# A change to a kernel

A Trainium2 kernel in Tile for eight cores. Each change is traced through the code before it is run; then its result is given, and at the end why.

## The inputs

From the reference program:

~~~python
D_MODEL = 1024
BATCH = 1
SEQ = 512
DEPTH = 1
HEAD_DIM = 64
D_MIX = D_MODEL
D_MIX_A = D_MIX // 2
D_MIX_B = D_MIX - D_MIX_A
N_HEADS_A = D_MIX_A // HEAD_DIM
DIFF_QK_DIM = HEAD_DIM // 2
N_HEADS_B = D_MIX_B // HEAD_DIM
GQA_GROUP = 4
N_KV_B = N_HEADS_B // GQA_GROUP
D_FF = ((8 * D_MODEL // 3 + 127) // 128) * 128
GRID_W = 64
ROPE_THETA = 10000.0
ROPE_AXIS_DIM = HEAD_DIM // 2
N_BUCKETS = 32
MAX_DISTANCE = 128
Q_BLOCK = 128
EPS = 1e-6
COLS_QA = N_HEADS_A * 2 * DIFF_QK_DIM
COLS_KA = N_HEADS_A * 2 * DIFF_QK_DIM
COLS_VA = N_HEADS_A * HEAD_DIM
COLS_QB = N_HEADS_B * HEAD_DIM
COLS_KB = N_KV_B * HEAD_DIM
COLS_VB = N_KV_B * HEAD_DIM
D_IN_PROJ = COLS_QA + COLS_KA + COLS_VA + COLS_QB + COLS_KB + COLS_VB
kernel_name = "hybrid_diffattn_gqa_axialrope_macaron"
_first_inputs = setup_float32
_narrow_inputs = setup_float32
~~~

The reference program's inputs, by name, type and shape, before any split over the cores:

~~~text
x: bfloat16 [1, 512, 1024]
ffn1_norm: bfloat16 [1, 1024]
ffn1_w_gate: bfloat16 [1, 1024, 2816]
ffn1_w_up: bfloat16 [1, 1024, 2816]
ffn1_w_down: bfloat16 [1, 2816, 1024]
mix_norm: bfloat16 [1, 1024]
w_in: bfloat16 [1, 1024, 2304]
lambda_q1: bfloat16 [1, 32]
lambda_k1: bfloat16 [1, 32]
lambda_q2: bfloat16 [1, 32]
lambda_k2: bfloat16 [1, 32]
diff_subln: bfloat16 [1, 64]
q_norm: bfloat16 [1, 64]
k_norm: bfloat16 [1, 64]
rel_bias: bfloat16 [32, 8]
w_out: bfloat16 [1, 1024, 1024]
ffn2_norm: bfloat16 [1, 1024]
ffn2_w_gate: bfloat16 [1, 1024, 2816]
ffn2_w_up: bfloat16 [1, 1024, 2816]
ffn2_w_down: bfloat16 [1, 2816, 1024]
final_norm: bfloat16 [1024]
~~~

## The kernel

This version passes the check below.

~~~python
import math
from contextlib import ExitStack
import numpy as np
import ml_dtypes
import concourse.bass as bass
from concourse import mybir
F32 = mybir.dt.float32
BF = mybir.dt.bfloat16
HF = mybir.dt.float16
AF = mybir.ActivationFunctionType
OP = mybir.AluOpType
AX = mybir.AxisListType
EPS = 1e-6
def input_shard_spec():
    return {
        "x": (None, "core_a", None),
        "ffn1_w_gate": (None, None, ("core_b", "hbm")),
        "ffn1_w_up": (None, None, ("core_b", "hbm")),
        "ffn1_w_down": (None, ("core_b", "hbm"), None),
        "ffn2_w_gate": (None, None, ("core_b", "hbm")),
        "ffn2_w_up": (None, None, ("core_b", "hbm")),
        "ffn2_w_down": (None, ("core_b", "hbm"), None),
        "rel_bias": (None, ("core_a", "core_b", "hbm")),
    }
def _consts():
    bf, hf = ml_dtypes.bfloat16, np.float16
    c = {}
    ident = np.eye(128)
    blk = np.zeros((128, 128))
    blk[:64, :64] = 1
    blk[64:, 64:] = 1
    sel2 = np.zeros((128, 4, 128))
    for R in range(8):
        for q in range(16):
            for h in range(4):
                sel2[R * 16 + q, h, (R // 4) * 64 + q * 4 + h] = 1
    c["cb"] = np.concatenate([blk, ident[::-1]], axis=1).astype(bf)
    c["cs"] = sel2.reshape(128, 512).astype(bf)
    rot = np.zeros((128, 128))
    for i in range(0, 128, 2):
        rot[i + 1, i] = -1.0
        rot[i, i + 1] = 1.0
    pos = np.arange(512)
    inv = 10000.0 ** (-np.arange(0, 32, 2, dtype=np.float32) / 32)
    ang = np.concatenate([(pos // 64)[:, None] * inv, (pos % 64)[:, None] * inv], axis=1)
    ang = np.repeat(ang, 2, axis=1).T
    sel1 = np.zeros((128, 32))
    for R in range(8):
        for q in range(16):
            sel1[R * 16 + q, (R // 4) * 16 + q] = 1
    c["csel"] = sel1.astype(hf)
    c["cf"] = np.concatenate([rot, np.concatenate([np.cos(ang)] * 2), np.concatenate([np.sin(ang)] * 2)], axis=1).astype(hf)
    rel = 511 - np.arange(1024)
    n = np.abs(rel)
    nf = np.maximum(n, 1).astype(np.float32)
    large = 8 + (np.log(nf / np.float32(8)) / np.float32(math.log(16)) * np.float32(8)).astype(np.int32)
    large = np.minimum(large, 15)
    bk = np.where(rel > 0, 16, 0) + np.where(n < 8, n, large)
    c["coh"] = (bk[None, :] == np.arange(32)[:, None]).astype(bf)
    c["cpair"] = np.kron(np.eye(32), np.ones((4, 4))).astype(np.float32)
    return c
def kernel(tc, ins, outs):
    with tc.manual_schedule():
        _body(tc, ins, outs)
ORDER = """
pB x1g6 qk x1g4 x1g3 kz0 kz1 pV x1g1 qr x1g5 sqB t1 S00 vT S30 S01 M00 pssB x1g0 TP30 rB M01 x1g2 S21 x1g7 prot M30
pvt E00 S10 t2 TP21 DA30 vb TP31 M10 E01 TA30 t3 S20 E10 M21 S11 TA01 XA30 TA00 qkB DA21 TP20 M20 XA00 S31 XA01 kBT
TA21 DA20 M11 TA10 XA21 SB0 M31 TA20 E11 SB1 MB0 SB2 DA31 XA20 TQ0 TA11 MB1 DB0 XA10 SB3 TA31 MB2 XA11 AA2 DB1 AA0
XA31 MB3 TB0 DB2 AA1 O10 O12 AA3 EB0 RA0 DB3 RA2 TQ1 CA0 CA2 O13 TB1 OA0 O11 OA2 AB0 TQ2 RA1 EB1 QA2 TB2 CA1 RB0 rS2
OA1 TQ3 OB0 RA3 EB2 TB3 QA1 CA3 AB1 QA0 Y0 OA3 EB3 rS0 Y1 rS1 QA3 RB1 AB2 rA1 rS3 AB3 Y3 RB2 rA3 nA0 Y2 RB3 OB1 nA1
OT0 OB2 nA2 OB3 OT1 nA3 OX0 OX1 OT3 OT2 OX3 OX2
"""
def _body(tc, ins, outs):
    nc = tc.nc
    out = outs[0]
    V, A, T, G, SP = nc.vector, nc.scalar, nc.tensor, nc.gpsimd, nc.sync
    cst = _consts()
    with ExitStack() as es:
        wp = es.enter_context(tc.sbuf_pool(name="wp", bufs=1))
        sb = es.enter_context(tc.sbuf_pool(name="sb", bufs=1))
        wk = es.enter_context(tc.sbuf_pool(name="wk", bufs=4))
        ps = es.enter_context(tc.psum_pool(name="ps", bufs=1))
        def bank(shape, dtype=F32, name="bank"):
            return ps.tile(shape, dtype, tag="bank", bufs=6, name=name)
        def aux(shape, dtype=F32, name="aux"):
            return ps.tile(shape, dtype, tag="aux", bufs=2, name=name)
        def sync_dep(inst, on):
            tc.add_manual_dep(inst.ins, on.ins.name,
                              mybir.DependencyInfo(mybir.DependencyClass.Sync, mybir.DependencyReason.DATA), reason="pace")
        def const(name, dt, eng, after=None):
            arr = cst[name]
            d = nc.inline_tensor(arr, name=name)
            tl = sb.tile(list(arr.shape), dt, name=name)
            i = eng.dma_start(out=tl[:], in_=d[:])
            if after is not None:
                sync_dep(i, after)
            return tl
        A.preload_act_table_set("natural_log_exp_and_others")
        wz = sb.tile([128, 512], BF, name="wz")
        V.memset(wz[:], 0.0)
        grow = sb.tile([24, 128], BF, name="grow")
        G.dma_start(out=grow[0:8, :], in_=ins["ffn1_norm"][0].rearrange("(c p) -> c p", p=128))
        ident = sb.tile([128, 128], BF, name="ident")
        G.memset(ident[:], 0.0)
        G.affine_select(out=ident[:], in_=ident[:], compare_op=OP.not_equal, fill=1.0, base=0,
                        pattern=[[-1, 128]], channel_multiplier=1)
        rb = sb.tile([32, 1], BF, name="rb")
        G.dma_start(out=rb[:], in_=ins["rel_bias"][:, :])
        coh = const("coh", BF, G)
        G.dma_start(out=grow[8:16, :], in_=ins["mix_norm"][0].rearrange("(c p) -> c p", p=128))
        G.dma_start(out=grow[16:24, :], in_=ins["ffn2_norm"][0].rearrange("(c p) -> c p", p=128))
        xt = [sb.tile([128, 1024], BF, name=f"x{t}") for t in range(2)]
        SP.dma_start(out=xt[0][:], in_=ins["x"][0, 0:128, :])
        SP.dma_start(out=xt[1][:], in_=ins["x"][0, 128:256, :])
        wgu1 = wp.tile([128, 8, 1408], BF, name="wgu1", tag="wgu")
        def load_gu(dst, wg, wu, groups, first=None):
            for lo, hi in groups:
                r = slice(lo * 128, hi * 128)
                q = [SP.dma_start(out=dst[:, lo:hi, 0:704], in_=wg[0, r, :].rearrange("(c p) f -> p c f", p=128)),
                     SP.dma_start(out=dst[:, lo:hi, 768:1408], in_=wu[0, r, 0:640].rearrange("(c p) f -> p c f", p=128))]
                if hi == 8:
                    q.append(SP.dma_start(out=dst[:, :, 704:768], in_=wu[0, :, 640:704].rearrange("(c p) f -> p c f", p=128)))
                if first is not None:
                    for i in q:
                        sync_dep(i, first)
        def load_d(dst, wd):
            SP.dma_start(out=dst[:, 0:5, :], in_=wd[0, 0:640, :].rearrange("(b p) d -> p b d", p=128))
            SP.dma_start(out=dst[64:128, 5, :], in_=wd[0, 640:704, :])
        load_gu(wgu1, ins["ffn1_w_gate"], ins["ffn1_w_up"], ((0, 1), (1, 2), (2, 4), (4, 6), (6, 8)))
        ones = sb.tile([128, 128], BF, name="ones")
        G.memset(ones[:], 1.0)
        wd1 = wp.tile([128, 6, 1024], BF, name="wd1")
        G.memset(wd1[0:64, 5, :], 0.0)
        load_d(wd1, ins["ffn1_w_down"])
        sel1 = const("csel", HF, SP)[:]
        pid = SP.partition_id()
        kvo = SP.snap((pid // 4) * 64)
        ho = SP.snap(pid * 64)
        wi = wp.tile([128, 8, 384], BF, name="wi")
        w_in = ins["w_in"][0]
        for k, off in enumerate([ho, 512 + ho, 1536 + ho, 2048 + kvo, 1024 + ho, 2176 + kvo]):
            SP.dma_start(out=wi[:, :, k * 64:(k + 1) * 64],
                         in_=w_in[:, bass.ds(off, 64)].rearrange("(c p) f -> p c f", p=128))
        epst = sb.tile([128, 2], F32, name="epst")
        G.memset(epst[:, 0:1], EPS)
        G.memset(epst[:, 1:2], EPS / 16)
        ones32 = sb.tile([128, 128], F32, name="ones32")
        G.memset(ones32[:], 1.0)
        e0 = sb.tile([128, 1], F32, name="e0")
        G.memset(e0[:], 1.0 / 128)
        gsf = sb.tile([128, 1], F32, name="gsf")
        G.memset(gsf[64:128], 1.0)
        wd2 = wp.tile([128, 6, 1024], BF, name="wd2")
        G.memset(wd2[0:64, 5, :], 0.0)
        hT = sb.tile([128, 6, 256], HF, name="hT")
        G.memset(hT[0:64, 5, :], 0.0)
        h2 = sb.tile([128, 6, 256], BF, name="h2")
        G.memset(h2[0:64, 5, :], 0.0)
        lamv = sb.tile([128, 4, 32], BF, name="lamv")
        for k, nm in enumerate(["lambda_q1", "lambda_k1", "lambda_q2", "lambda_k2"]):
            G.dma_start(out=lamv[:, k, :], in_=ins[nm][0:1, :].broadcast_to([128, 32]))
        gqk = sb.tile([128, 1], BF, name="gqk")
        G.dma_start(out=gqk[0:64], in_=ins["q_norm"][0].rearrange("(p o) -> p o", o=1))
        G.dma_start(out=gqk[64:128], in_=ins["k_norm"][0].rearrange("(p o) -> p o", o=1))
        gsl = sb.tile([128, 1], BF, name="gsl")
        G.dma_start(out=gsl[0:64], in_=ins["diff_subln"][0].rearrange("(p o) -> p o", o=1))
        gf = sb.tile([128, 256], BF, name="gf")
        cb = const("cb", BF, SP)
        blk, flip = cb[:, 0:128], cb[:, 128:256]
        cf = const("cf", HF, SP)
        rot, cos, sin = cf[:, 0:128], cf[:, 128:640], cf[:, 640:1152]
        kz = [sb.tile([128, 512], HF, name=f"kz{m}") for m in range(3)]
        for m in range(3):
            G.memset(kz[m][:], 0.0)
        x2z = sb.tile([128, 8, 2, 32, 4], BF, name="x2z")
        G.memset(x2z[:], 0.0)
        vb = sb.tile([128, 4, 2, 65], BF, name="vb")
        G.memset(vb[:], 1.0)
        gqf = sb.tile([128, 1], F32, name="gqf")
        G.tensor_scalar(out=gqf[0:64], in0=gqk[0:64], scalar1=0.125, scalar2=None, op0=OP.mult)
        G.tensor_scalar(out=gqf[64:128], in0=gqk[64:128], scalar1=1.0, scalar2=None, op0=OP.mult)
        G.tensor_scalar(out=gsf[0:64], in0=gsl[0:64], scalar1=0.8, scalar2=None, op0=OP.mult)
        rotg = sb.tile([128, 128], HF, name="rotg")
        cosg = sb.tile([128, 512], HF, name="cosg")
        def lnexp(outt, ss, scale, eps=0):
            A.activation(out=outt, in_=ss, func=AF.Ln, bias=epst[0:ss.shape[0], eps:eps + 1], scale=scale)
            A.activation(out=outt, in_=outt, func=AF.Exp, scale=-0.5)
        def warm(n, name):
            pw = bank([128, 512], name=name)
            for _ in range(n):
                T.matmul(pw[:], lhsT=wz[:, 0:128], rhs=wz[:], start=True, stop=True, skip_group_check=True)
        warm(6, "pw0")
        ss0 = sb.tile([128, 2], F32, name="ss0")
        junk = sb.tile([128, 1024], BF, name="junk", tag="junk0")
        junkv = sb.tile([128, 1024], BF, name="junkv", tag="junk1")
        A.activation(out=junk[:], in_=xt[0][:], func=AF.Square, accum_out=ss0[:, 0:1])
        xnT = sb.tile([128, 8, 256], HF, name="xnT")
        gT = sb.tile([128, 3, 8], F32, name="gT")
        pT = [bank([128, 4, 256], BF, name=f"pT{k}") for k in range(2)]
        for c in range(8):
            T.transpose(pT[c // 4][:, c % 4, 0:128], xt[0][:, c * 128:(c + 1) * 128], ident[:])
        pg = aux([128, 8], BF, name="pg")
        T.transpose(pg[:], grow[0:8, :], ident[0:8, 0:8])
        g1f = sb.tile([128, 8], F32, name="g1f")
        V.tensor_scalar(out=g1f[:], in0=pg[:], scalar1=1.0 / 16, scalar2=None, op0=OP.mult)
        for c in range(8):
            T.transpose(pT[c // 4][:, c % 4, 128:256], xt[1][:, c * 128:(c + 1) * 128], ident[:])
        for c in range(8):
            if c >= 4:
                A.activation(out=xnT[:, c, :], in_=pT[c // 4][:, c % 4, :], func=AF.Copy, scale=g1f[:, c:c + 1])
            else:
                V.tensor_scalar(out=xnT[:, c, :], in0=pT[c // 4][:, c % 4, :], scalar1=g1f[:, c:c + 1], scalar2=None, op0=OP.mult)
        V.tensor_tensor_reduce(out=junkv[:], in0=xt[1][:], in1=xt[1][:], scale=1.0, scalar=0.0,
                               op0=OP.mult, op1=OP.add, accum_out=ss0[:, 1:2])
        r0 = sb.tile([128, 2], F32, name="r0")
        lnexp(r0[:], ss0[:], 1.0 / 1024)
        A.preload_act_table_set("silu_and_others")
        r16 = sb.tile([128, 2], F32, name="r16")
        V.tensor_scalar(out=r16[:], in0=r0[:], scalar1=16.0, scalar2=None, op0=OP.mult)
        dg = sb.tile([128, 2, 128], F32, name="dg")
        for t in range(2):
            V.tensor_scalar(out=dg[:, t, :], in0=ident[:], scalar1=r16[:, t:t + 1], scalar2=None, op0=OP.mult)
        r128 = sb.tile([128, 2], F32, name="r128")
        V.tensor_scalar(out=r128[:], in0=r0[:], scalar1=128.0, scalar2=None, op0=OP.mult)
        def gu(acc, w, rhs, b, c):
            o = acc[b][:] if b < 5 else acc[b][:]
            if b < 5:
                T.matmul(o[:, 0:256], lhsT=w[:, c, b * 128:(b + 1) * 128], rhs=rhs(c),
                         start=(c == 0), stop=(c == 7), skip_group_check=True)
                return T.matmul(o[:, 256:512], lhsT=w[:, c, 768 + b * 128:896 + b * 128], rhs=rhs(c),
                         start=False, stop=(c == 7), skip_group_check=True)
            else:
                T.matmul(o[:, 0:256], lhsT=w[:, c, 640:768], rhs=rhs(c),
                         start=(c == 0), stop=(c == 7), skip_group_check=True)
        def finish(acc, b, rbt, ht, hs):
            lo = 0 if b < 5 else 64
            n = 128 if b < 5 else 64
            tg = wk.tile([128, 256], F32, name="tg", tag="e0")
            V.tensor_tensor(out=tg[lo:128], in0=acc[b][0:n, 0:256], in1=rbt[0:n, :], op=OP.mult)
            s = wk.tile([128, 256], F32, name="sg", tag="e1")
            A.activation(out=s[lo:128], in_=tg[lo:128], func=AF.Silu)
            def second():
                u = acc[b][:, 256:512] if b < 5 else acc[b][64:128, 0:256]
                V.scalar_tensor_tensor(out=ht[lo:128, b, :], in0=s[lo:128], scalar=hs, in1=u, op0=OP.mult, op1=OP.mult)
            return second
        def swiglu(w, rhs, rbt, ht, hs, KO, M, mid, post=None):
            acc = [bank([128, 512], name=f"acc{b}") for b in range(6)]
            for c in range(KO):
                for b in range(5):
                    i = gu(acc, w, rhs, b, c)
                if c == M - 1:
                    mid()
            if post is not None:
                post(i)
            prev = None
            for b in range(6):
                for c in range(KO if b < 5 else 0, 8):
                    gu(acc, w, rhs, b, c)
                nxt = finish(acc, b, rbt, ht, hs)
                if prev is not None:
                    prev()
                prev = nxt
            prev()
        rb1 = sb.tile([128, 256], F32, name="rb1")
        gmx = sb.tile([128, 8, 1], F32, name="gmx")
        bvec = sb.tile([1, 1024], BF, name="bvec")
        bdram = nc.dram_tensor("bias_vec", [1024], BF)
        bw = sb.tile([128, 896], BF, name="bw")
        def mid1():
            pg = aux([128, 24], BF, name="pg")
            T.transpose(pg[:], grow[:], ident[0:24, 0:24])
            V.tensor_copy(out=gT[:].rearrange("p k c -> p (k c)"), in_=pg[:])
            V.tensor_scalar(out=gmx[:, :, 0], in0=gT[:, 1, :], scalar1=1.0 / 16, scalar2=None, op0=OP.mult)
            prb = aux([128, 256], name="prb")
            for t in range(2):
                T.matmul(prb[:, t * 128:(t + 1) * 128], lhsT=ones32[:], rhs=dg[:, t, :], start=True, stop=True, skip_group_check=True)
            V.tensor_copy(out=rb1[:], in_=prb[:])
            bias_vec()
        def bias_vec():
            pbs = [aux([1, 512], name="pb") for k in range(2)]
            for k in range(2):
                T.matmul(pbs[k][:], lhsT=rb[:], rhs=coh[:, k * 512:(k + 1) * 512], start=True, stop=True)
                A.activation(out=bvec[:, k * 512:(k + 1) * 512], in_=pbs[k][:], func=AF.Copy)
            SP.dma_start(out=bdram[:].rearrange("(o f) -> o f", o=1), in_=bvec[:])
            SP.dma_start(out=bw[:], in_=bass.AP(bdram, 0, [[1, 128], [1, 896]]))
        swiglu(wgu1, lambda c: xnT[:, c, :], rb1, hT, 0.25, 6, 3, mid1)
        A.preload_act_table_set("natural_log_exp_and_others")
        part1 = [[sb.tile([128, 512], HF, name=f"part1_{t}{d}", tag=f"part{t}{d}") for d in range(2)] for t in range(2)]
        rc1 = [[sb.tile([128, 512], HF, name=f"rc1_{t}{d}") for d in range(2)] for t in range(2)]
        hall = [[sb.tile([128, 8, 128], HF, name=f"hall{t}{k}") for k in range(2)] for t in range(2)]
        rall = [sb.tile([128, 8, 32], HF, name=f"rall{t}") for t in range(2)]
        oall = sb.tile([128, 8, 64], BF, name="oall")
        xall = [sb.tile([128, 8, 128], BF, name=f"xall{k}") for k in range(2)]
        rall2 = sb.tile([128, 8, 32], F32, name="rall2")
        part2 = [[sb.tile([128, 512], BF, name=f"part2_{t}{d}", tag=f"part{t}{d}") for d in range(2)] for t in range(2)]
        rc2 = [[sb.tile([128, 512], BF, name=f"rc2_{t}{d}") for d in range(2)] for t in range(2)]
        fall = [sb.tile([128, 8, 256], BF, name=f"fall{k}") for k in range(2)]
        flat = [rc1[t][d] for t in range(2) for d in range(2)] + hall[0] + hall[1] + rall + [oall] + xall + [rall2] + \
               [rc2[t][d] for t in range(2) for d in range(2)] + fall
        cc = es.enter_context(tc.collective(replica_groups=[list(range(8))], shared_outs=[x[:] for x in flat], sems=len(flat)))
        sem_of = {id(x): s for x, s in zip(flat, cc.sems)}
        def send(dst, src, **pat):
            s = sem_of[id(dst)]
            n = cc.remote_dma_broadcast_einops(dst[:], src, remote_sem=s, **pat)
            cc.wait_inc(s, n, acquire=[dst[:]])
        x1p = [bank([128, 8, 2, 16], name=f"x1p{t}") for t in range(2)]
        x1v = [x1p[t][:].rearrange("p c a q -> p c (a q)") for t in range(2)]
        hnT = sb.tile([128, 2, 8, 32], HF, name="hnT")
        sq1 = sb.tile([128, 2, 8, 32], BF, name="sq1")
        x1s = sb.tile([128, 8, 64], F32, name="x1s")
        r1 = sb.tile([128, 2, 32], HF, name="r1")
        r1f = sb.tile([128, 2, 32], F32, name="r1f")
        rnat = sb.tile([128, 512], HF, name="rnat")
        bt = sb.tile([128, 896], F32, name="bt")
        gate = []
        def down1(t, d, bs, pd):
            for b in bs:
                T.matmul(pd[:], lhsT=hT[:, b, t * 128:(t + 1) * 128], rhs=wd1[:, b, d * 512:(d + 1) * 512],
                         start=(b == 0), stop=(b == 5))
        def share1(t, d, pd):
            V.scalar_tensor_tensor(out=part1[t][d][:], in0=pd[:], scalar=r128[:, t:t + 1],
                                   in1=xt[t][:, d * 512:(d + 1) * 512], op0=OP.mult, op1=OP.add)
            send(rc1[t][d], part1[t][d][:], rearrange="R (S q) f -> S (R q) f")
        def gather_x1(t):
            for c in range(8):
                T.matmul(x1p[t][:, c, :, :], lhsT=rc1[t][c // 4][:, (c % 4) * 128:(c % 4 + 1) * 128], rhs=sel1, start=True, stop=True, skip_group_check=True)
            for k in range(2):
                ck = slice(4 * k, 4 * k + 4)
                V.tensor_tensor(out=hnT[:, t, ck], in0=x1v[t][:, ck], in1=gmx[:, ck].broadcast_to([128, 4, 32]), op=OP.mult)
                send(hall[t][k], hnT[:, t, ck].rearrange("p c f -> p (c f)"), repeat="R p f -> S p R f")
            A.activation(out=sq1[:, t], in_=x1v[t], func=AF.Square, scale=1.0 / 16)
        def norm_x1(t):
            pss = aux([128, 32], name="pss1")
            for c in range(8):
                gate.append(T.matmul(pss[:], lhsT=ones, rhs=sq1[:, t, c, :], start=(c == 0), stop=(c == 7)))
            A.activation(out=r1f[:, t], in_=pss[:], func=AF.Ln, bias=epst[:, 1:2], scale=1.0 / 1024)
            A.activation(out=r1[:, t], in_=r1f[:, t], func=AF.Exp, scale=-0.5)
            send(rall[t], r1[:, t], repeat="R p f -> S p R f")
            for a in range(2):
                A.activation(out=x1s[:, :, (2 * a + t) * 16:(2 * a + t + 1) * 16], in_=x1v[t][:, :, a * 16:(a + 1) * 16], func=AF.Copy, scale=0.25)
        def nat_r(t):
            for a in range(2):
                V.tensor_copy(out=rnat[:, (2 * a + t) * 128:(2 * a + t + 1) * 128].rearrange("p (r i) -> p r i", r=8),
                              in_=rall[t][:].rearrange("p r (a i) -> p a r i", a=2)[:, a])
        def proj(p, k, t):
            po = p[:].rearrange("p (a t r i) -> p t a r i", a=2, t=2, r=8)[:, t]
            for c in range(8):
                T.matmul(po, lhsT=wi[:, c, k * 128:(k + 1) * 128],
                         rhs=hall[t][c // 4][:].rearrange("p r (c a i) -> p c a r i", a=2, i=16)[:, c % 4],
                         start=(c == 0), stop=(c == 7), skip_group_check=True)
        for t, d in ((0, 0), (0, 1), (1, 0)):
            pd = bank([128, 512], name="pd1")
            down1(t, d, range(6), pd)
            share1(t, d, pd)
        for h in range(2):
            hs = slice(512 + h * 256, 768 + h * 256)
            pd = bank([128, 256], name="pd1h")
            for b in range(6):
                T.matmul(pd[:], lhsT=hT[:, b, 128:256], rhs=wd1[:, b, hs], start=(b == 0), stop=(b == 5))
            V.scalar_tensor_tensor(out=part1[1][1][:, h * 256:(h + 1) * 256], in0=pd[:], scalar=r128[:, 1:2],
                                   in1=xt[1][:, hs], op0=OP.mult, op1=OP.add)
            if h == 0:
                gather_x1(0)
        send(rc1[1][1], part1[1][1][:], rearrange="R (S q) f -> S (R q) f")
        norm_x1(0)
        lsum = sb.tile([128, 2], F32, name="lsum")
        ljunk = sb.tile([128, 32], F32, name="ljunk")
        for k in range(2):
            V.tensor_tensor_reduce(out=ljunk[:], in0=lamv[:, 2 * k, :], in1=lamv[:, 2 * k + 1, :], scale=1.0, scalar=0.0,
                                   op0=OP.mult, op1=OP.add, accum_out=lsum[:, k:k + 1])
        lexp = sb.tile([128, 2], F32, name="lexp")
        A.activation(out=lexp[:], in_=lsum[:], func=AF.Exp)
        nlam = sb.tile([128, 1], F32, name="nlam")
        V.tensor_tensor(out=nlam[:], in0=lexp[:, 1:2], in1=lexp[:, 0:1], op=OP.subtract)
        V.tensor_scalar(out=nlam[:], in0=nlam[:], scalar1=-0.2, scalar2=None, op0=OP.add)
        G.tensor_scalar(out=rotg[:], in0=rot, scalar1=gqf[:], scalar2=None, op0=OP.mult)
        G.tensor_scalar(out=cosg[:], in0=cos, scalar1=gqf[:], scalar2=None, op0=OP.mult)
        warm(2, "pw1")
        pA = bank([128, 512], name="pA")
        pV = bank([128, 512], name="pV")
        pB = bank([128, 512], name="pB")
        proj(pA, 0, 0)
        gather_x1(1)
        proj(pB, 1, 0)
        norm_x1(1)
        nat_r(0)
        for lo, hi in ((0, 4), (4, 7)):
            pb = aux([128, 512], name="pbt")
            for j in range(lo, hi):
                T.matmul(pb[:, (j - lo) * 128:(j - lo + 1) * 128], lhsT=bw[:, 768 - 128 * j:896 - 128 * j], rhs=flip,
                         start=True, stop=True, skip_group_check=True)
            A.activation(out=bt[:, lo * 128:hi * 128], in_=pb[:, 0:(hi - lo) * 128], func=AF.Copy)
        proj(pV, 2, 0)
        nat_r(1)
        proj(pA, 0, 1)
        wo = wp.tile([128, 8, 1024], BF, name="wo")
        for lo in (0, 64):
            i = SP.dma_start(out=wo[lo:lo + 64], in_=ins["w_out"][0, lo * 8:lo * 8 + 512, :].rearrange("(r p) d -> p r d", p=64))
            sync_dep(i, gate[-1])
        wgu2 = wp.tile([128, 8, 1408], BF, name="wgu2", tag="wgu")
        load_gu(wgu2, ins["ffn2_w_gate"], ins["ffn2_w_up"], ((0, 2), (2, 4), (4, 6), (6, 8)), gate[-1])
        sync_dep(SP.dma_start(out=wd2[:, 0:2, :], in_=ins["ffn2_w_down"][0, 0:256, :].rearrange("(b p) d -> p b d", p=128)), gate[-1])
        sync_dep(SP.dma_start(out=wd2[:, 2:4, :], in_=ins["ffn2_w_down"][0, 256:512, :].rearrange("(b p) d -> p b d", p=128)), gate[-1])
        x1g = sb.tile([128, 8, 64], F32, name="x1g")
        qk = sb.tile([128, 512], HF, name="qk")
        qr = sb.tile([128, 512], HF, name="qr")
        sqB = sb.tile([128, 512], BF, name="sqB")
        vT = sb.tile([128, 512], BF, name="vT")
        rB = sb.tile([128, 512], HF, name="rB")
        rBf = sb.tile([128, 512], F32, name="rBf", tag="junk0")
        t1 = sb.tile([128, 512], HF, name="t1")
        t2 = sb.tile([128, 512], HF, name="t2")
        t3 = sb.tile([128, 512], HF, name="t3")
        qkB = sb.tile([128, 512], HF, name="qkB")
        rz = sb.tile([128, 4, 3], F32, name="rz")
        c2 = sb.tile([128, 4], F32, name="c2")
        nm = sb.tile([128, 4, 3], F32, name="nm")
        oA = sb.tile([128, 4, 64], F32, name="oA")
        o1 = sb.tile([128, 4, 65], F32, name="o1")
        ez = sb.tile([128, 4], F32, name="ez")
        junkm = sb.tile([128, 512], BF, name="junkm", tag="junk1")
        osb = sb.tile([128, 4, 128], BF, name="osb")
        osend = sb.tile([128, 8, 4, 16], BF, name="osend")
        sqA = sb.tile([128, 64], BF, name="sqA")
        ssA = sb.tile([128, 4], F32, name="ssA")
        rA = sb.tile([128, 4], F32, name="rA")
        st = {}
        ops = {}
        def op(name, eng, dur, deps, alloc=(), free=()):
            def deco(f):
                ops[name] = f
                return f
            return deco
        @op("pB", "PE", 1.05, [])
        def _():
            proj(pB, 1, 1)
        @op("pV", "PE", 1.05, ["pB"])
        def _():
            proj(pV, 2, 1)
        @op("vT", "V", 0.6, ["pV"], free=("bank",))
        def _():
            V.tensor_tensor(out=vT[:], in0=pV[:], in1=rnat[:], op=OP.mult)
        @op("pvt", "PE", 0.25, ["vT"], alloc=("aux",))
        def _():
            st["pvt"] = aux([128, 4, 128], BF, name="pvt")
            for g in range(4):
                T.transpose(st["pvt"][:, g, :], vT[:, g * 128:(g + 1) * 128], ident[:])
        @op("vb", "A", 0.5, ["pvt"], free=("aux",))
        def _():
            A.activation(out=vb[:, :, :, 0:64], in_=st["pvt"][:].rearrange("p g (h v) -> p g h v", h=2), func=AF.Copy)
        @op("qk", "V", 0.6, [], free=("bank",))
        def _():
            V.scalar_tensor_tensor(out=qk[:], in0=pA[:], scalar=32 ** -0.25, in1=rnat[:], op0=OP.mult, op1=OP.mult)
        @op("kz0", "V", 0.2, ["qk"])
        def _():
            V.tensor_copy(out=kz[0][0:32, :], in_=qk[64:96, :])
        @op("kz1", "A", 0.52, ["qk"])
        def _():
            A.activation(out=kz[1][32:64, :], in_=qk[96:128, :], func=AF.Copy)
        @op("qr", "V", 0.6, ["pB"], free=("bank",))
        def _():
            V.tensor_tensor(out=qr[:], in0=pB[:], in1=rnat[:], op=OP.mult)
        @op("sqB", "A", 0.52, ["qr"])
        def _():
            A.activation(out=sqB[:], in_=qr[:], func=AF.Square)
        @op("t1", "G", 1.1, ["qr"])
        def _():
            G.tensor_tensor(out=t1[:], in0=qr[:], in1=cosg[:], op=OP.mult)
        @op("prot", "PE", 0.27, ["qr"], alloc=("bank",))
        def _():
            st["prot"] = bank([128, 512], name="prot")
            T.matmul(st["prot"][:], lhsT=rotg[:], rhs=qr[:], start=True, stop=True)
        @op("t2", "V", 0.6, ["prot"], free=("bank",))
        def _():
            V.tensor_tensor(out=t2[:], in0=st["prot"][:], in1=sin, op=OP.mult)
        @op("t3", "V", 0.335, ["t1", "t2"])
        def _():
            V.tensor_tensor(out=t3[:], in0=t1[:], in1=t2[:], op=OP.add)
        @op("pssB", "PE", 0.27, ["sqB"], alloc=("bank",))
        def _():
            st["pssB"] = bank([128, 512], name="pssB")
            T.matmul(st["pssB"][:], lhsT=blk, rhs=sqB[:], start=True, stop=True)
        @op("rB", "A", 1.1, ["pssB"], free=("bank",))
        def _():
            A.activation(out=rBf[:], in_=st["pssB"][:], func=AF.Ln, bias=epst[:, 0:1], scale=1.0 / 64)
            A.activation(out=rB[:], in_=rBf[:], func=AF.Exp, scale=-0.5)
        @op("qkB", "V", 0.335, ["t3", "rB"])
        def _():
            V.tensor_tensor(out=qkB[:], in0=t3[:], in1=rB[:], op=OP.mult)
        @op("kBT", "V", 0.2, ["qkB"])
        def _():
            V.tensor_copy(out=kz[2][0:64, :], in_=qkB[64:128, :])
        for c in range(8):
            @op(f"x1g{c}", "G", 0.41, [])
            def _(c=c):
                G.tensor_scalar(out=x1g[:, c, :], in0=x1s[:, c, :], scalar1=gT[:, 2, c:c + 1], scalar2=None, op0=OP.mult)
        FLIP = {(2, 0), (2, 1), (3, 0), (3, 1)}
        def av(pO, eT, rev, h):
            for kb in range(4):
                T.matmul(pO, lhsT=eT[:, 3 - kb if rev else kb, :], rhs=vb[:, kb, h, :], start=(kb == 0), stop=(kb == 3), skip_group_check=True)
        for g in range(4):
            sl = slice(g * 128, (g + 1) * 128)
            for m in (0, 1):
                @op(f"S{g}{m}", "PE", 0.27, [f"kz{m}"], alloc=("bank",))
                def _(g=g, m=m, sl=sl):
                    pS = bank([128, 512], name="pS")
                    T.matmul(pS[:], lhsT=qk[:, sl], rhs=kz[m][:], start=True, stop=True)
                    st["S", g, m] = pS
                if (g, m) in FLIP:
                    @op(f"M{g}{m}", "V", 0.61, [f"S{g}{m}"], free=("bank",))
                    def _(g=g, m=m):
                        V.tensor_tensor_reduce(out=junkm[:], in0=st["S", g, m][:], in1=bt[:, 384 - 128 * g:896 - 128 * g], scale=-1.0, scalar=3.0e38,
                                               op0=OP.add, op1=OP.min, accum_out=nm[:, g, m:m + 1])
                    @op(f"DA{g}{m}", "G", 0.575, [f"M{g}{m}"], alloc=("D",))
                    def _(g=g, m=m):
                        D = wk.tile([128, 1, 128], BF, name="D")
                        G.tensor_scalar(out=D[:, 0, :], in0=ident[:], scalar1=nm[:, g, m:m + 1], scalar2=None, op0=OP.mult)
                        st["D", g, m] = D
                    @op(f"TP{g}{m}", "PE", 0.527, [f"kz{m}"], alloc=("bank",))
                    def _(g=g, m=m, sl=sl):
                        pE = bank([128, 4, 128], name="pEa")
                        T.matmul(pE[:], lhsT=flip, rhs=bw[:, 128 * g:128 * g + 512], start=True, stop=False, skip_group_check=True)
                        for j in range(4):
                            T.matmul(pE[:, j, :], lhsT=kz[m][:, (3 - j) * 128:(4 - j) * 128], rhs=qk[:, sl], start=False, stop=False, skip_group_check=True)
                        st["TA", g, m] = pE
                    @op(f"TA{g}{m}", "PE", 0.263, [f"DA{g}{m}", f"TP{g}{m}"], free=("D",))
                    def _(g=g, m=m):
                        T.matmul(st["TA", g, m][:], lhsT=ones[:], rhs=st["D", g, m][:].broadcast_to([128, 4, 128]), start=False, stop=True, skip_group_check=True)
                    @op(f"XA{g}{m}", "A", 0.5, [f"TA{g}{m}"], alloc=(f"eT{m}",), free=("bank",))
                    def _(g=g, m=m):
                        eT = wk.tile([128, 4, 128], BF, tag=f"eT{m}", name="eT")
                        A.activation(out=eT[:], in_=st["TA", g, m][:], func=AF.Exp)
                        st["XA", g, m] = eT
                    continue
                @op(f"M{g}{m}", "V", 0.61, [f"S{g}{m}"], alloc=("sb",), free=("bank",))
                def _(g=g, m=m):
                    sbias = wk.tile([128, 512], F32, name="sbias")
                    V.tensor_tensor_reduce(out=sbias[:], in0=st["S", g, m][:], in1=bt[:, 384 - 128 * g:896 - 128 * g], scale=-1.0, scalar=3.0e38,
                                           op0=OP.add, op1=OP.min, accum_out=nm[:, g, m:m + 1])
                    st["b", g, m] = sbias
                @op(f"E{g}{m}", "A", 0.62, [f"M{g}{m}"], alloc=(f"e{m}",), free=("sb",))
                def _(g=g, m=m):
                    e = wk.tile([128, 512], BF, tag=f"e{m}", name="e")
                    A.activation(out=e[:], in_=st["b", g, m][:], func=AF.Exp, scale=-1.0, bias=nm[:, g, m:m + 1])
                    st["e", g, m] = e
                @op(f"TA{g}{m}", "PE", 0.25, [f"E{g}{m}"], alloc=("aux",), free=(f"e{m}",))
                def _(g=g, m=m):
                    pE = aux([128, 4, 128], BF, name="pE")
                    for kb in range(4):
                        T.transpose(pE[:, kb, :], st["e", g, m][:, kb * 128:(kb + 1) * 128], ident[:])
                    st["TA", g, m] = pE
                @op(f"XA{g}{m}", "A", 0.48, [f"TA{g}{m}"], alloc=(f"eT{m}",), free=("aux",))
                def _(g=g, m=m):
                    eT = wk.tile([128, 4, 128], BF, tag=f"eT{m}", name="eT")
                    A.activation(out=eT[:], in_=st["TA", g, m][:], func=AF.Copy)
                    st["XA", g, m] = eT
            @op(f"AA{g}", "PE", 0.27, [f"XA{g}0", f"XA{g}1", "vb"], alloc=("bank",), free=("eT0", "eT1"))
            def _(g=g):
                pO = bank([128, 2, 65], name="pO")
                for m in range(2):
                    av(pO[:, m, :], st["XA", g, m], (g, m) in FLIP, 0)
                st["AA", g] = pO
            @op(f"O1{g}", "A", 0.105, [f"AA{g}"])
            def _(g=g):
                A.activation(out=o1[:, g, :], in_=st["AA", g][:, 0, :], func=AF.Copy)
            @op(f"RA{g}", "V", 0.145, [f"O1{g}"])
            def _(g=g):
                z1 = o1[:, g, 64:65]
                V.reciprocal(out=rz[:, g, 1:2], in_=st["AA", g][:, 1, 64:65])
                V.scalar_tensor_tensor(out=ez[:, g:g + 1], in0=z1, scalar=EPS, in1=z1, op0=OP.mult, op1=OP.mult)
            @op(f"CA{g}", "V", 0.07, [f"RA{g}"])
            def _(g=g):
                V.tensor_scalar(out=c2[:, g:g + 1], in0=o1[:, g, 64:65], scalar1=nlam[:], scalar2=rz[:, g, 1:2], op0=OP.mult, op1=OP.mult)
            @op(f"OA{g}", "V", 0.196, [f"CA{g}"], free=("bank",))
            def _(g=g):
                V.scalar_tensor_tensor(out=oA[:, g, :], in0=st["AA", g][:, 1, 0:64], scalar=c2[:, g:g + 1], in1=o1[:, g, 0:64], op0=OP.mult, op1=OP.add)
            @op(f"QA{g}", "V", 0.145, [f"OA{g}"])
            def _(g=g):
                V.tensor_tensor_reduce(out=sqA[:], in0=oA[:, g, :], in1=oA[:, g, :], scale=1.0 / 64, scalar=0.0,
                                       op0=OP.mult, op1=OP.add, accum_out=ssA[:, g:g + 1])
            @op(f"rS{g}", "V", 0.07, [f"QA{g}"])
            def _(g=g):
                V.tensor_tensor(out=ssA[:, g:g + 1], in0=ssA[:, g:g + 1], in1=ez[:, g:g + 1], op=OP.add)
            if g % 2:
                @op(f"rA{g}", "A", 0.33, [f"rS{g}", f"rS{g - 1}"])
                def _(g=g):
                    A.activation(out=rA[:, g - 1:g + 1], in_=ssA[:, g - 1:g + 1], func=AF.Ln)
                    A.activation(out=rA[:, g - 1:g + 1], in_=rA[:, g - 1:g + 1], func=AF.Exp, scale=-0.5)
            @op(f"nA{g}", "V", 0.163, [f"rA{g | 1}"])
            def _(g=g):
                V.tensor_scalar(out=osb[:, g, 0:64], in0=oA[:, g, :], scalar1=rA[:, g:g + 1], scalar2=None, op0=OP.mult)
            @op(f"SB{g}", "PE", 0.27, ["kBT"], alloc=("bank",))
            def _(g=g, sl=sl):
                pS = bank([128, 512], name="pS")
                T.matmul(pS[:], lhsT=qkB[:, sl], rhs=kz[2][:], start=True, stop=True)
                st["SB", g] = pS
            @op(f"MB{g}", "V", 0.6, [f"SB{g}"], free=("bank",))
            def _(g=g):
                V.tensor_reduce(out=nm[:, g, 2:3], in_=st["SB", g][:], axis=AX.X, op=OP.max, negate=True)
            @op(f"DB{g}", "G", 0.575, [f"MB{g}"], alloc=("D",))
            def _(g=g):
                D = wk.tile([128, 1, 128], BF, name="D")
                G.tensor_scalar(out=D[:, 0, :], in0=ident[:], scalar1=nm[:, g, 2:3], scalar2=None, op0=OP.mult)
                st["D", g] = D
            @op(f"TQ{g}", "PE", 0.264, ["kBT"], alloc=("bank",))
            def _(g=g, sl=sl):
                pE = bank([128, 4, 128], name="pEb")
                for kb in range(4):
                    T.matmul(pE[:, kb, :], lhsT=kz[2][:, kb * 128:(kb + 1) * 128], rhs=qkB[:, sl], start=(kb == 0), stop=False, skip_group_check=True)
                st["TB", g] = pE
            @op(f"TB{g}", "PE", 0.263, [f"DB{g}", f"TQ{g}"], free=("D",))
            def _(g=g):
                T.matmul(st["TB", g][:], lhsT=ones[:], rhs=st["D", g][:].broadcast_to([128, 4, 128]), start=False, stop=True, skip_group_check=True)
            @op(f"EB{g}", "A", 0.5, [f"TB{g}"], alloc=("eT2",), free=("bank",))
            def _(g=g):
                eT = wk.tile([128, 4, 128], BF, tag="eT2", name="eT")
                A.activation(out=eT[:], in_=st["TB", g][:], func=AF.Exp)
                st["XB", g] = eT
            @op(f"AB{g}", "PE", 0.14, [f"EB{g}", "vb"], alloc=("bank",), free=("eT2",))
            def _(g=g):
                pO = bank([128, 65], name="pO")
                av(pO[:], st["XB", g], 0, 1)
                st["AB", g] = pO
            @op(f"RB{g}", "V", 0.08, [f"AB{g}"])
            def _(g=g):
                V.reciprocal(out=rz[:, g, 2:3], in_=st["AB", g][:, 64:65])
            @op(f"OB{g}", "A", 0.16, [f"RB{g}"], free=("bank",))
            def _(g=g):
                A.activation(out=osb[:, g, 64:128], in_=st["AB", g][:, 0:64], func=AF.Copy, scale=rz[:, g, 2:3])
            @op(f"OT{g}", "PE", 0.1, [f"nA{g}", f"OB{g}"], alloc=("aux",))
            def _(g=g):
                pOT = aux([128, 128], BF, name="pOT")
                T.transpose(pOT[:], osb[:, g, :], ident[:])
                st["OT", g] = pOT
            @op(f"OX{g}", "A" if g < 3 else "V", 0.2, [f"OT{g}"], free=("aux",))
            def _(g=g):
                if g < 3:
                    A.activation(out=osend[:, :, g, :], in_=st["OT", g][:].rearrange("p (s i) -> p s i", s=8), func=AF.Copy, scale=gsf[:])
                    return
                V.tensor_scalar(out=osend[:, :, g, :], in0=st["OT", g][:].rearrange("p (s i) -> p s i", s=8), scalar1=gsf[:], scalar2=None, op0=OP.mult)
        for k, d in enumerate(("EB1", "EB2", "EB3", "AB3")):
            @op(f"Y{k}", "PE", 0.264, [d], alloc=("bank",), free=("bank",))
            def _():
                warm(1, "pwY")
        for name in ORDER.split():
            ops.pop(name)()
        send(oall, osend[:].rearrange("p s g i -> p s (g i)"), rearrange="R p S f -> S p R f")
        warm(4, "pw3")
        pYs = [bank([128, 2, 64], name=f"pY{k}") for k in range(4)]
        xs = [sb.tile([128, 2, 4, 4, 32], BF, name=f"xs{k}", tag=f"junk{k}") for k in range(2)]
        x2 = sb.tile([128, 8, 64], F32, name="x2")
        sq2 = sb.tile([128, 8, 64], BF, name="sq2")
        for k in range(2):
            for c0 in (4 * k, 4 * k + 2):
              for c in (c0, c0 + 1):
                for r in range(8):
                    T.matmul(pYs[c // 2][:, c % 2, :], lhsT=wo[:, r, c * 128:(c + 1) * 128], rhs=oall[:, r, :],
                             start=(r == 0), stop=(r == 7), skip_group_check=True)
              for c in (c0, c0 + 1):
                V.scalar_tensor_tensor(out=xs[k][:, :, 0, c % 4, :], in0=pYs[c // 2][:, c % 2, :].rearrange("p (a t) -> p a t", a=2), scalar=gT[:, 2, c:c + 1],
                                       in1=x1g[:, c, :].rearrange("p (a t) -> p a t", a=2), op0=OP.mult, op1=OP.add)
            A.activation(out=xs[k][:, :, 3, :, :], in_=xs[k][:, :, 0, :, :], func=AF.Copy)
            for j in (1, 2):
                V.tensor_copy(out=xs[k][:, :, j, :, :], in_=xs[k][:, :, 0, :, :])
            send(xall[k], xs[k][:].rearrange("p a j c t -> p (a j) (c t)"), rearrange="R p S f -> S p R f")
        for k in range(2):
            ck = slice(4 * k, 4 * k + 4)
            for m in (2 * k, 2 * k + 1):
                V.tensor_tensor(out=x2[:, 2 * m:2 * m + 2, :], in0=pYs[m][:], in1=x1s[:, 2 * m:2 * m + 2, :], op=OP.add)
            A.activation(out=sq2[:, ck, :], in_=x2[:, ck, :], func=AF.Square)
        warm(4, "pw4")
        def rhs2(c):
            return xall[c // 4][:].rearrange("p r (c t i) -> p c t r i", c=4, t=2)[:, c % 4]
        rb2 = sb.tile([128, 256], F32, name="rb2")
        rcol = sb.tile([128, 2], F32, name="rcol")
        late = []
        def post2(i):
            q = [SP.dma_start(out=wd2[64:128, 5, :], in_=ins["ffn2_w_down"][0, 640:704, :]),
                 SP.dma_start(out=wd2[:, 4, :], in_=ins["ffn2_w_down"][0, 512:640, :]),
                 SP.dma_start(out=gf[:], in_=bass.AP(ins["final_norm"], 0, [[0, 32], [256, 4], [1, 256]]))]
            late.extend([const("cs", BF, SP)[:], const("cpair", F32, SP)])
            for k in q:
                sync_dep(k, i)
        def mid2():
            pss = aux([128, 64], name="pss2")
            for c in range(8):
                T.matmul(pss[:], lhsT=ones, rhs=sq2[:, c, :], start=(c == 0), stop=(c == 7))
            r2 = sb.tile([128, 64], F32, name="r2")
            lnexp(r2[:], pss[:], 1.0 / 1024)
            A.preload_act_table_set("silu_and_others")
            rs2 = sb.tile([128, 2, 4, 32], F32, name="rs2")
            for j in range(4):
                V.tensor_copy(out=rs2[:, :, j, :], in_=r2[:].rearrange("p (a t) -> p a t", a=2))
            send(rall2, rs2[:].rearrange("p a j t -> p (a j) t"), rearrange="R p S f -> S p R f")
            V.tensor_copy(out=rb2[:].rearrange("p (t r i) -> p t r i", t=2, r=8), in_=rall2[:].rearrange("p r (t i) -> p t r i", t=2))
        swiglu(wgu2, rhs2, rb2, h2, 1.0, 4, 1, mid2, post2)
        for t in range(2):
            for a in range(2):
                for h in range(4):
                    G.tensor_copy(out=x2z[:, 2 * h:2 * h + 2, t, a * 16:(a + 1) * 16, h], in_=x2[:, 2 * h:2 * h + 2, (2 * a + t) * 16:(2 * a + t + 1) * 16])
        sel2, pair = late
        A.preload_act_table_set("natural_log_exp_and_others")
        prc = aux([128, 2], name="prc")
        for t in range(2):
            T.matmul(prc[:, t:t + 1], lhsT=rb2[:, t * 128:(t + 1) * 128], rhs=e0[:], start=True, stop=True, skip_group_check=True)
        V.tensor_scalar(out=rcol[:], in0=prc[:], scalar1=0.5, scalar2=None, op0=OP.mult)
        def resid2(t):
            pf = aux([128, 256], name="pf")
            for c in range(8):
                T.matmul(pf[:, (c % 2) * 128:(c % 2 + 1) * 128], lhsT=x2z[:, c, t].rearrange("p x h -> p (x h)"), rhs=ident[:],
                         start=(c == 0), stop=False, skip_group_check=True)
            return pf
        def down2(t, d, hs):
            for h in hs:
                pd = bank([128, 256], name="pd2")
                for b in range(6):
                    T.matmul(pd[:], lhsT=h2[:, b, t * 128:(t + 1) * 128], rhs=wd2[:, b, d * 512 + h * 256:d * 512 + (h + 1) * 256],
                             start=(b == 0), stop=(b == 5))
                if h == 0:
                    V.tensor_scalar(out=part2[t][d][:, 0:256], in0=pd[:], scalar1=rcol[:, t:t + 1], scalar2=None, op0=OP.mult)
                else:
                    A.activation(out=part2[t][d][:, 256:512], in_=pd[:], func=AF.Copy, scale=rcol[:, t:t + 1])
            if 1 in hs:
                send(rc2[t][d], part2[t][d][:], rearrange="R (S q) f -> S (R q) f")
        def sum2(t, d, pf):
            for h in range(2):
                T.matmul(pf[:], lhsT=sel2[:, (2 * d + h) * 128:(2 * d + h + 1) * 128], rhs=rc2[t][d][:, h * 256:(h + 1) * 256],
                         start=False, stop=(d == 1 and h == 1), skip_group_check=True)
        ssf = sb.tile([128, 2], F32, name="ssf")
        rf = sb.tile([128, 2], F32, name="rf")
        junkf = sb.tile([128, 256], BF, name="junkf")
        fo = sb.tile([128, 2, 256], BF, name="fo")
        def square(t, pf):
            A.activation(out=junkf[:], in_=pf[:], func=AF.Square, accum_out=ssf[:, t:t + 1])
        def pairs(t):
            pp = bank([128, 1], name="pp")
            T.matmul(pp[:], lhsT=pair[:], rhs=ssf[:, t:t + 1], start=True, stop=True)
            lnexp(rf[:, t:t + 1], pp[:], 1.0 / 1024)
        def final(t, pf):
            V.scalar_tensor_tensor(out=fo[:, t], in0=pf[:], scalar=rf[:, t:t + 1], in1=gf[:], op0=OP.mult, op1=OP.mult)
            send(fall[t], fo[:, t], repeat="R p f -> S p R f")
            for a in range(2):
                (SP if a == 0 or t == 0 else A).dma_start(
                    out=bass.AP(out, (2 * a + t) * 131072, [[256, 64], [16384, 8], [1, 256]]), in_=fall[t][a * 64:(a + 1) * 64, :, :])
        pf0 = resid2(0)
        down2(0, 0, (0, 1))
        down2(0, 1, (0, 1))
        pf1 = resid2(1)
        down2(1, 0, (0, 1))
        sum2(0, 0, pf0)
        sum2(0, 1, pf0)
        square(0, pf0)
        down2(1, 1, (0,))
        pairs(0)
        down2(1, 1, (1,))
        final(0, pf0)
        sum2(1, 0, pf1)
        sum2(1, 1, pf1)
        square(1, pf1)
        pairs(1)
        final(1, pf1)
~~~

## The check

Each version is built for the chip and then run in the instruction-level simulator with its race detector on. The run must end, and the outputs must be finite and agree with the reference within bounds. A version can fail by a data race, a semaphore race, a deadlock, NaN or inf, wrong values, a read of memory that it has not written, or a refusal by the build. The simulator fills memory that was never written with NaN and refuses most reads of bytes that still belong to an earlier tile. Tile gives a tile its slot at its first write; tiles of one tag take their slots in the order in which the code first writes them, while other ready work may be reordered; a deadlock over slots is found when the kernel is built.

## Change 1, to the kernel above

~~~diff
--- before.py
+++ after.py
@@ -4,6 +4,8 @@
 import ml_dtypes
 import concourse.bass as bass
 from concourse import mybir
+from concourse.libnrt import CoreAddress
+from concourse.replica_groups import get_dma_mask_from_physical, logical_to_physical_core_id
 F32 = mybir.dt.float32
 BF = mybir.dt.bfloat16
 HF = mybir.dt.float16
@@ -736,9 +738,22 @@
             pp = bank([128, 1], name="pp")
             T.matmul(pp[:], lhsT=pair[:], rhs=ssf[:, t:t + 1], start=True, stop=True)
             lnexp(rf[:, t:t + 1], pp[:], 1.0 / 1024)
+        def gather(t):
+            s = sem_of[id(fall[t])]
+            for arm in tc.SwitchCoreId([mybir.EngineType.Pool], n=128):
+                rank = arm.logical % 8
+                phys = [logical_to_physical_core_id(arm.logical - rank + r, 0) for r in range(8)]
+                to0 = [get_dma_mask_from_physical(phys[r], phys[0]) for r in range(8)]
+                if rank:
+                    dst = CoreAddress.from_physical(phys[0])
+                    cc.remote_dma(fall[t][:, rank, :], fo[:, t], remote_sem=s, pid=dst.pnc, routing_id=dst.rid,
+                                  dma_engine_mask=to0[rank])
+                else:
+                    cc.wait_inc(s, sum(bin(m).count("1") for m in to0[1:]), acquire=[fall[t][:]])
         def final(t, pf):
             V.scalar_tensor_tensor(out=fo[:, t], in0=pf[:], scalar=rf[:, t:t + 1], in1=gf[:], op0=OP.mult, op1=OP.mult)
-            send(fall[t], fo[:, t], repeat="R p f -> S p R f")
+            V.tensor_copy(out=fall[t][:, 0, :], in_=fo[:, t])
+            gather(t)
             for a in range(2):
                 (SP if a == 0 or t == 0 else A).dma_start(
                     out=bass.AP(out, (2 * a + t) * 131072, [[256, 64], [16384, 8], [1, 256]]), in_=fall[t][a * 64:(a + 1) * 64, :, :])
~~~

### Trace

1. The hunks in order:
   - Two imports: `CoreAddress`, and `get_dma_mask_from_physical, logical_to_physical_core_id`. No buffer is touched.
   - A new `gather(t)`: a `tc.SwitchCoreId([mybir.EngineType.Pool], n=128)` whose arms either issue `cc.remote_dma(fall[t][:, rank, :], fo[:, t], ...)` or run `cc.wait_inc(s, ...)`. It touches `fall[t]` ([128, 8, 256] BF), `fo` ([128, 2, 256] BF) and the semaphore of `fall[t]`.
   - In `final(t, pf)`, the broadcast `send(fall[t], fo[:, t], repeat="R p f -> S p R f")` goes. `V.tensor_copy(out=fall[t][:, 0, :], in_=fo[:, t])` and `gather(t)` come in. The output DMAs are unchanged context.

2. Names and shapes. `sem_of[id(fall[t])]` exists, because `flat` ends with `+ fall` and `sem_of` is built from `flat`. `fall[t][:, rank, :]` is [128, 256], `fo[:, t]` is [128, 256], and both are BF. For `arm.logical` = 0, `rank` = 0; for 3, 3; for 127, 7. For logical 3, `phys` covers logical 0 to 7; for 127 it covers 120 to 127. The indices stay in range.

3. Is the `tensor_copy` legal? Source and destination are both SBUF, BF, 256 elements per partition, on VectorE. `fo[:, t]` is written just before by `V.scalar_tensor_tensor`, and Tile's dependency tracking orders the two. All inputs are in SBUF and start at partition 0. This closes.

4. Semaphore count on core 0. The wait is for `sum(bin(m).count("1") for m in to0[1:])`, the number of set bits in the masks of ranks 1 to 7. Each of those ranks issues one `remote_dma` with `dma_engine_mask=to0[rank]`, computed from the same `phys` list.
   - The total fits if each engine in the mask posts one increment. The Trainium skill's DMA page says that each participating engine's last descriptor is a strongly ordered +1, which agrees in kind.
   - The exact increment of `cc.remote_dma` is not printed. The former code took `n` from the call, so this cannot be confirmed.
   - The wait is for the full sum over all seven senders, so no partial subset can satisfy it. Each `t` has its own semaphore, so `t=0` and `t=1` do not mix.

5. Could the wait on core 0 close a cycle? For `t=0`, core 0 waits on Pool for `fo[:, 0]` of ranks 1 to 7. Those ranks need `pf0`, which needs `rc2[0][0]` and `rc2[0][1]`. Core 0 sends both in `down2(0, 0, ...)` and `down2(0, 1, ...)`, ahead of `final(0, pf0)`. The send of `rc2[1][1]` in `down2(1, 1, (1,))` also precedes `final(0, pf0)` in the code. For `t=1`, the other ranks need only `rc2[1][*]`, already sent. There is no cycle.

6. Can a remote write collide on core 0? Ranks 1 to 7 write `fall[t][:, 1..7, :]`, and the local copy writes `fall[t][:, 0, :]`. These are disjoint. `fall` has its own tiles `fall0` and `fall1` in `sb`, without a shared tag, so no other tile lives there. `fall` is listed in `shared_outs`; the handshake that says the receiver is ready is not printed. Nothing printed shows a race.
   - The read on core 0 by the output DMAs follows `wait_inc(..., acquire=[fall[t][:]])` and the copy. Core 0 has all eight slots when it stores.

7. Who writes `fall[t]` on cores 1 to 7? On core 3:
   - slot 0 is written by `V.tensor_copy(out=fall[t][:, 0, :], in_=fo[:, t])`, which holds core 3's own `fo`;
   - `cc.remote_dma(fall[t][:, rank, :], fo[:, t], ..., pid=dst.pnc, routing_id=dst.rid)` goes to `phys[0]`, that is core 0, and not to core 3's SBUF;
   - no core addresses core 3's `fall[t]` any more, because the broadcast with pattern `R p f -> S p R f` in `final` was the only one that wrote it and has been removed.
   So slots 1 to 7 of `fall0` and `fall1` have no writer on cores 1 to 7.

8. Does anything read them there? The loop after `gather(t)` lies outside every arm:
   `(SP if a == 0 or t == 0 else A).dma_start(out=bass.AP(out, ...), in_=fall[t][a * 64:(a + 1) * 64, :, :])`.
   It runs on all eight cores and takes all eight slots. First trip, `t=0, a=0`: partitions 0 to 63, 8 x 256 elements each, of which 7 x 256 were never written on core 3. Last trip, `t=1, a=1`: the same for partitions 64 to 127. The simulator fills such memory with NaN, so 7/8 of each of these stores on cores 1 to 7 carries NaN into `out`. The eighth slot is also misplaced: rank 3's rows land at row group 0, since the `out` pattern's [16384, 8] dimension runs over ranks.

9. Could the store on cores 1 to 7 run before anything, or be excluded? Nothing in `gather` skips it for `rank > 0`, and the arms only wrap the remote DMA and the wait. Could an earlier tenant's value sit there? `fall` is a separate `sb` tile from `bufs=1` with no `tag=` sharing, so the bytes hold the NaN fill rather than another tile's data.

10. Does `out` on cores 1 to 7 count? `input_shard_spec` lists inputs only, and no printed line names core 0 as the only source of the result. The former `send` gave every core the full `fall`, consistent with a replicated result. Gathering only to core 0 would suit a check that reads only core 0; whether it does is not printed. Even then the NaN passes through a DMA on seven cores.

11. Other places. `fo[:, t]` as the remote source uses separate halves for `t=0` and `t=1`, so the second `scalar_tensor_tensor` does not overwrite the first half while it may be in flight. SBUF growth is zero, as no tile is added. The Trainium skill does not say how the conditional remote DMA inside a switch is built.

12. Weighing. Core 0 looks complete and ordered, with the mask-bit count as its riskiest item. On cores 1 to 7 the unconditional store reads seven unwritten slots on every schedule. The forecast is NaN in the outputs of those cores, with the same fault describable as an unwritten read. The remaining doubt is whether only core 0's output is examined.

Verdict before the run: it produces NaN or inf (chance of passing: 35 in 100).

### Result

The version read memory that it had not written, or went out of bounds.

~~~text
concourse.bass_interp.WorkerFailure: Worker process crashed during simulation: 2 (exit code 1), 3 (exit code 1), 4 (exit code 1), 5 (exit code 1), 6 (exit code 1), 7 (exit code 1)
Worker 2 raised RuntimeError: Attempt to read data for sbuf tensor fall0_429 (id: 91) accessed memory that's partially uninitialized
(The other workers' errors are in this exception's `raised`, and on stderr.)
~~~

## Trying a fix

Steps 7 and 8 found it: worker 2's read of `fall0_429` is the first of the unconditional stores, with slots 1 to 7 unwritten outside core 0. Both stores of each `t` belong in the arm that receives, on Pool, the engine that `SwitchCoreId` names.

~~~diff
--- before.py
+++ after.py
@@ -751,11 +751,11 @@
                 else:
                     cc.wait_inc(s, sum(bin(m).count("1") for m in to0[1:]), acquire=[fall[t][:]])
+                    for a in range(2):
+                        G.dma_start(
+                            out=bass.AP(out, (2 * a + t) * 131072, [[256, 64], [16384, 8], [1, 256]]), in_=fall[t][a * 64:(a + 1) * 64, :, :])
         def final(t, pf):
             V.scalar_tensor_tensor(out=fo[:, t], in0=pf[:], scalar=rf[:, t:t + 1], in1=gf[:], op0=OP.mult, op1=OP.mult)
             V.tensor_copy(out=fall[t][:, 0, :], in_=fo[:, t])
             gather(t)
-            for a in range(2):
-                (SP if a == 0 or t == 0 else A).dma_start(
-                    out=bass.AP(out, (2 * a + t) * 131072, [[256, 64], [16384, 8], [1, 256]]), in_=fall[t][a * 64:(a + 1) * 64, :, :])
         pf0 = resid2(0)
         down2(0, 0, (0, 1))
~~~

Only rank 0 reads `fall[t]`, and its Pool stores wait for that arm's count and for the copy into slot 0. Core 0 has issued every `rc2` send before `gather(0)`, so its Pool wait closes no cycle. Two risks remain: the mask-bit count, which the crash may have hidden, and a check that also examines `out` on cores 1 to 7, which is now unwritten there. The change's design makes the latter less likely. Chance of passing: 66 in 100.

The patched version passed the check.

The pass confirms that the arm's stores read written bytes on core 0, and that an unwritten `out` on cores 1 to 7 is accepted; the patched version was not run on a chip. The patch cures the fault. It gives up the `SP` and `A` queues, so the stores' waits now hold Pool. "is the first of the unconditional stores" is not shown by the name alone: `fall0_429` fits both `t=0` stores. The copy into slot 0 is now unused on cores 1 to 7.

## Why change 1 failed

The deciding rule, that a read must find written bytes, comes from the message and the stated check. Before the change, `send(fall[t], fo[:, t], repeat="R p f -> S p R f")` pushed every core's rows to every core and, through its `acquire=`, held the later reads of `fall[t]`. Nothing was run on a chip.

The trace in hindsight. The cause was reached; steps 7 and 8 decided it. The outcome was put wrongly. Step 8, "carries NaN into `out`", and step 12, "The forecast is NaN in the outputs", are false: the simulator refuses the store's read, so no NaN reaches `out`. Step 10, "the NaN passes through a DMA on seven cores", is false for the same reason. Step 12 did add that it was "describable as an unwritten read". Step 5, "core 0 waits on Pool", is false of that version: `wait_inc` executes nothing and holds no engine; core 0's later accesses to `fall[t]` wait. In the patched version Pool does wait, because it issues the stores. Steps 4, 6 and 10 rested on things that are not printed. The patched version's pass settles step 10's doubt, since cores 1 to 7 store nothing and were accepted, and gives no sign against step 4's count. Step 8's "rank 3's rows land at row group 0" did not come about in the run either: the refused store was to carry them, and the patched version has no such store on cores 1 to 7.

To carry over. When a broadcast is replaced by a gather to one core, check every read of the receiving buffer that still runs on the other cores, and find who writes each slot there.
